# A change to a kernel

A Trainium2 kernel in raw Bass. Each change is traced through the code before it is run; then its result is given, and at the end why.

## The inputs

From the reference program:

~~~python
D_MODEL = 1024
BATCH = 1
SEQ = 256
DEPTH = 1
MLA_HEADS = 8
MLA_Q_RANK = 384
MLA_KV_RANK = 256
MLA_NOPE = 64
MLA_ROPE = 32
MLA_V = 64
MLA_SCALE = 1.0 / math.sqrt(MLA_NOPE + MLA_ROPE)
ROPE_THETA = 10000.0
FOX_HEADS = 8
FOX_DIM = 64
FOX_SCALE = 1.0 / math.sqrt(FOX_DIM)
D_FF = 2816
CONV_WIDTH = 3
BLOCK_Q = 128
EPS = 1e-6
N_ADA = 6
IN_SPLITS = (
    MLA_Q_RANK,
    MLA_KV_RANK,
    MLA_ROPE,
    FOX_HEADS * FOX_DIM,
    FOX_HEADS * FOX_DIM,
    FOX_HEADS * FOX_DIM,
    FOX_HEADS,
    D_MODEL,
    D_MODEL,
)
D_IN = sum(IN_SPLITS)
IN_OFFSETS = tuple(int(v) for v in np.cumsum(IN_SPLITS)[:-1])
D_MIX = D_MODEL
D_CONV = D_MIX // 2
D_ATTN = D_MIX - D_CONV
CONV_GROUPS = 8
HEAD_DIM = 64
V_DIM = 2 * HEAD_DIM
N_HEADS = D_ATTN // V_DIM
Q_WIDTH = N_HEADS * 2 * HEAD_DIM
D_IN_2 = 3 * D_CONV + 2 * Q_WIDTH + N_HEADS * V_DIM
Q_BLOCK = 128
N_EXPERT_GROUPS = 4
EXPERTS_PER_GROUP = 8
TOP_K = 2
D_EXPERT = D_MODEL // 2
_drawn_inputs = setup_inputs
def setup_inputs(seed=0):
    out = dict(first_inputs(seed))
    for name, value in second_inputs(seed + 1).items():
        if name != "x":
            out[name + "_2"] = value
    return out
def setup_inputs(seed=0):
    import zlib
    import numpy as np
    out = dict(_drawn_inputs(seed))
    spreads = {}
    factors = {'q_norm_g': 3.365,
     'kv_norm_g': 2.671,
     'conv_b': 3.641,
     'q_norm_g_2': 2.728,
     'k_norm_g_2': 3.502,
     'lambda_k2_2': 3.998,
     'conv_out_g_2': 11.115,
     'attn_subln_g_2': 12.358,
     'ffn_norm_g_2': 5.17}
    for name, (base, spread) in spreads.items():
        noise = np.random.default_rng([zlib.crc32(name.encode()), seed]).standard_normal(out[name].shape)
        drawn = base * np.exp(spread * noise) if base else spread * noise
        out[name] = __import__('jax').numpy.asarray(drawn.astype(out[name].dtype))
    for name, factor in factors.items():
        out[name] = (out[name] * factor).astype(out[name].dtype)
    return out
~~~

## The kernel

This version passes the check below. Parts that the changes do not touch are left out, as marked.

~~~python
import math
from contextlib import ExitStack
import numpy as np
import concourse.bass as bass
from concourse import mybir
F32 = mybir.dt.float32
F32R = mybir.dt.float32r
I32 = mybir.dt.int32
ALU = mybir.AluOpType
ACT = mybir.ActivationFunctionType
AX_X = mybir.AxisListType.X
P = 128
SEQ = 256
TT = SEQ // P
D = 1024
KD = D // P
EPS = 1e-6
# ... lines 18 to 29 left out
D_CONV = 512
# ... lines 31 to 40 left out
CHUNK = 2 * 520
CHUNKS = 4
ROW = {}
# ... lines 44 to 52 left out
XT_BASE = {0: 0, 1: 4, 2: 4 + KD, 4: 4 + 3 * KD}
SQ_BASE = {0: 0, 1: KD, 2: 2 * KD}
IN_BASE = {0: 0, 1: KD, 3: 2 * KD}
# ... lines 56 to 64 left out
def build(nc, t, out):
    ctx = ExitStack()
    sems = {}
    def S(name):
        if name not in sems:
            sems[name] = ctx.enter_context(nc.semaphore(name))
        return sems[name]
    def sb(name, shape, dt=F32):
        return ctx.enter_context(nc.sbuf_tensor(name, shape, dt))
    with ctx:
        ps = ctx.enter_context(nc.psum_tensor("ps", [P, 8, 512], F32))
        ring = sb("ring", [P, RING1, SLOT])
        work = sb("work", [P, 2 * SLOT])
        with nc.sbuf_tensor("wl", [P, CHUNKS, CHUNK], F32R) as wl:
            pass
        slot6 = sb("slot6", [P, SLOT])
        with nc.sbuf_tensor("wh", [P, CHUNKS, CHUNK], F32R) as wh:
            pass
        slot3 = sb("slot3", [P, SLOT])
        with nc.sbuf_tensor("hL", [P, KD, SEQ], F32R) as hL:
            pass
        slot7a = sb("slot7a", [P, KD * SEQ])
        hH = sb("hH", [P, KD, SEQ], F32R)
        aH = sb("aH", [P, 12, SEQ], F32R)
        aL = sb("aL", [P, 12, SEQ], F32R)
        xT = sb("xT", [P, KD, SEQ])
        wa = sb("wa", [P, 3072])
        wb = sb("wb", [P, 4096])
        wc = sb("wc", [P, 1920])
        colT = sb("colT", [P, 3 * P])
        adaT = sb("adaT", [P, 6 * KD])
        cact = sb("cact", [P, KD])
        c_rows = sb("c_rows", [KD, P])
        scale_m = sb("scale_m", [P, KD])
        scale_f = sb("scale_f", [P, KD])
# ... lines 100 to 105 stand in the diff
        tri, ones = tri_ones[:, 0:P], tri_ones[:, P:2 * P]
        mask = sb("mask", [P, 3 * P])
        minus_half = sb("minus_half", [P, 16])
        invf = sb("invf", [P, HALF])
# ... lines 110 to 114 left out
        ms = sb("ms", [P, 16])
        rstd = sb("rstd", [P, 16])
# ... lines 117 to 122 left out
        nFT = sb("nFT", [HEADS, SEQ])
# ... lines 124 to 132 left out
        rows = wc[:, 0:3 * P].rearrange("p (i n) -> p i n", i=3)
        ada_rows = (wc[:, 3 * P:3 * P + 512], flatE[:, 0:512], wc[:, 3 * P:3 * P + 512])
        x_tok = wa[:, 0:TT * D].rearrange("p (t d) -> p t d", t=TT)
        n_sq = wb[:, 0:KD * SEQ].rearrange("p (k n) -> p k n", k=KD)
        n_t = wb[:, KD * SEQ:2 * KD * SEQ].rearrange("p (k n) -> p k n", k=KD)
        n_row = wc[:, 1152:1152 + SEQ]
        CKQ = Q_RANK + KV_RANK + ROPE
        cqkv = wc[:, 0:TT * CKQ].rearrange("p (t n) -> p t n", t=TT)
# ... lines 141 to 145 left out
        v_tok = wb[:, 3072:4096].rearrange("p (t n) -> p t n", t=TT)
        rope_tmp = wc[:, 1408:1920].rearrange("p (i n) -> p i n", i=2)
        sig = flatE[:, 0:4096].rearrange("p (m n) -> p m n", m=16)
        qT = flatE[:, 4096:6144].rearrange("p (h n) -> p h n", h=HEADS)
# ... lines 150 to 155 stand in the diff
            i = (a - 2 * HEADS) % 4
            return prob[:, i, :] if i < 3 else wa[:, 1024:1024 + 3 * P]
        yF = wb[:, 0:2048].rearrange("p (m n) -> p m n", m=KD)
        conv = flatE[:, 0:2048].rearrange("p (b m n) -> p b m n", b=2, m=4)
        actF = flatE[:, 2048:3072].rearrange("p (b m n) -> p b m n", b=2, m=2)
        q2 = wa[:, 0:1024].rearrange("p (t n) -> p t n", t=TT)
        k2 = wa[:, 1024:2048].rearrange("p (t n) -> p t n", t=TT)
        v2 = wa[:, 2048:3072].rearrange("p (t n) -> p t n", t=TT)
# ... lines 164 to 166 left out
        cz = wb[:, 2048:3072].rearrange("p (m n) -> p m n", m=4)
# ... lines 168 to 172 left out
        squares_junk = wa[:, 1408:1408 + SEQ].rearrange("p (t n) -> p t n", t=TT)
# ... lines 174 to 209 left out
        def rows_of(w, c0, n, k0=0, kn=None):
# ... lines 211 to 213 left out
        def item(name, kn, n, srcs, per_chunk, acc=None):
# ... lines 215 to 242 left out
        for i, acc in enumerate((2, 0, 0, 0)):
# ... lines 244 to 264 left out
        for nm, c, acc in (("q2", 3, 0), ("k2", 4, 2), ("v2", 5, 0), ("xc", 0, 2), ("cg", 2, 0), ("bg", 1, 0)):
# ... lines 266 to 268 left out
        IT = {}
        n_chunk = n_ada = 0
        loaded = [0] * 8
        for i, it in enumerate(items):
# ... lines 273 to 297 left out
        def _(sp):
            def load_rows():
                n_rows = 0
                sp.wait_ge(S("row_steps"), 1)
                def row_dma(r, src, c0=0, n=P):
                    i, p0 = divmod(r, P)
                    k = src.shape[0]
                    sp.dma_start(rows[p0:p0 + k, i, c0:c0 + n], src).then_inc(S("rows_loaded"), 16)
# ... lines 306 to 321 left out
            for i, it in enumerate(items):
                if i == RING1:
                    load_rows()
                if i >= RING1:
                    before = items[i - RING1]
                    if before["chunks"]:
                        sp.wait_ge(S("chunk_low"), before["c1"])
                    else:
                        sp.wait_ge(S("ada_used"), before["ada"])
                for c0, n, src in it["srcs"]:
                    sp.dma_start(slot_view(it)[:, :, c0:c0 + n], src).then_inc(S(f"slot{it['slot']}_loaded"), 16)
            def expert(w, e, c0, n):
                return w[e][:, c0:c0 + n] if isinstance(e, int) else w[bass.ds(e, 1)].rearrange("e p n -> (e p) n")[:, c0:c0 + n]
            def load(i, w, e, k0, kn, width, name):
                sp.dma_start(slot(i)[:, k0 * width:(k0 + kn) * width], expert(w, e, k0 * width, kn * width)).then_inc(S(name), 16)
            def load_half7(dst, e, k0):
                sp.dma_start(dst, expert(w_gate, e, D_EXP * k0, D_EXP * 4)).then_inc(S("slot7_loaded"), 16)
# ... lines 339 to 364 left out
            for i in sorted(last, key=lambda i: last[i]["c1"]):
                sp.wait_ge(S("chunk_low"), last[i]["c1"])
# ... lines 367 to 373 left out
            sp.wait_ge(S("chunk_used"), n_chunk)
# ... lines 375 to 420 left out
        def _(pool):
            chain = [0]
            def link(ins):
                chain[0] += 1
                ins.then_inc(S("pool_chain"), 1)
                pool.wait_ge(S("pool_chain"), chain[0])
# ... lines 427 to 445 left out
            def power(name, n, count=1):
                pool.wait_ge(S(f"{name}_ms"), count)
                nc.gpsimd.tensor_tensor(rstd[:, 0:n], ms[:, 0:n], minus_half[:, 0:n], ALU.pow)\
# ... lines 449 to 452 left out
            power("norm", TT, 3)
            pool.wait_ge(S("norm_ms"), 4)
            nc.gpsimd.tensor_tensor(rstd[:, TT:2 * TT], ms[:, TT:2 * TT], minus_half[:, 0:TT], ALU.pow)\
# ... lines 456 to 461 stand in the diff
                    .then_inc(S("sub_rstd"), 1)
            power("cv", 16)
            power("norm", TT, 5)
        @block.scalar
        def _(act):
            chain = [0]
            def link(ins):
                chain[0] += 1
                ins.then_inc(S("act_chain"), 1)
                act.wait_ge(S("act_chain"), chain[0])
            def split(name, a=0, b=None):
                it = IT[name]
                for ci in range(a, len(it["chunks"]) if b is None else b):
                    c = it["c0"] + ci
                    if ci == 0:
                        act.wait_ge(S(f"slot{it['slot']}_loaded"), it["loaded"])
                    if c >= CHUNKS:
                        act.wait_ge(S("chunk_used"), c - CHUNKS + 1)
                    src, n = raw_chunk(it, ci)
                    nc.scalar.activation(wh[:, c % CHUNKS, 0:n], src, ACT.Copy).then_inc(S("chunk_high"), 1)
            def done(name):
                act.wait_ge(S("chunk_used"), IT[name]["c1"])
# ... lines 484 to 493 left out
            def norm_square(n, k, ready):
                act.wait_ge(S("xT_ready"), ready)
                nc.scalar.activation(n_sq[:, k, :], xT[:, k, :], ACT.Square).then_inc(S("norm_sq"), 1)
# ... lines 497 to 499 left out
            def norm_high(n, shift, k0=0, k1=KD):
                for k in range(k0, k1):
                    act.wait_ge(S("norm_t"), IN_BASE[n] + k + 1)
                    if shift is None:
                        ins = nc.scalar.activation(hH[:, k, :], n_t[:, k, :], ACT.Copy)
                    else:
                        ins = nc.scalar.activation(hH[:, k, :], n_t[:, k, :], ACT.Identity, bias=shift[:, k:k + 1])
                    ins.then_inc(S("norm_high"), 1)
# ... lines 508 to 511 left out
            nc.scalar.activation(trig[:, 4], trig[:, 2], ACT.Sin, scale=0.5).then_inc(S("rope_steps"), 1)
# ... lines 513 to 526 left out
            for i in range(2):
                nc.scalar.activation(fqT[:, 2 * i:2 * i + 2, :].rearrange("p a b -> p (a b)"), ps[:, IT["fq"]["acc"] + i, :],
                                     ACT.Copy, scale=FOX_SCALE).then_inc(S("fq_out"), 1)
# ... lines 530 to 532 left out
            for i in range(2):
                nc.scalar.activation(fkT[:, 2 * i:2 * i + 2, :].rearrange("p a b -> p (a b)"), ps[:, IT["fk"]["acc"] + i, :],
                                     ACT.Copy).then_inc(S("fk_out"), 1)
# ... lines 536 to 549 left out
            def uq_out(i):
                for tt in range(TT):
                    nc.scalar.activation(q_tok[:, tt, 4 * i:4 * i + 4, :].rearrange("p h n -> p (h n)"),
                                         ps[:, IT[f"uq{i}"]["acc"] + tt, 0:384], ACT.Copy).then_inc(S("uq_out"), 1)
            def ukv_out(i):
                for tt in range(TT):
# ... lines 556 to 558 left out
                    nc.scalar.activation(v_tok[:, tt, 256 * i:256 * i + 256].rearrange("p (h n) -> p h n", h=4),
                                         kv[:, :, NOPE:NOPE + VDIM], ACT.Copy).then_inc(S("ukv_out"), 1)
# ... lines 561 to 570 left out
            def gate_out(j):
# ... lines 572 to 574 left out
                for i in range(2):
                    nc.scalar.activation(sig[:, 4 * j + 2 * i:4 * j + 2 * i + 2, :].rearrange("p a b -> p (a b)"),
                                         ps[:, IT[f"g{j}"]["acc"] + i, :], ACT.Copy).then_inc(S("gate_out"), 1)
            split("g1", 0, 2)
            gate_out(0)
            for i in range(4):
                act.wait_ge(S("k_turned"), i + 1)
                nc.scalar.activation(kT[0:QK, 2 * i:2 * i + 2, :].rearrange("p a b -> p (a b)"), ps[0:QK, 6 + i % 2, :],
                                     ACT.Copy).then_inc(S("kT_out"), 1)
# ... lines 584 to 589 left out
            def turn_out(a):
# ... lines 591 to 593 left out
                nc.scalar.activation(pT[:, a % 2, :], ps[:, 4, 0:3 * P], ACT.Copy).then_inc(S("att_pT"), 1)
            def o_high(j):
                act.wait_ge(S("att_pv"), 2 * j + 2)
                nc.scalar.activation(aH[:, (j + 4) % 8, :], ps[:, 5 + j % 2, 0:SEQ], ACT.Copy).then_inc(S("o_high"), 1)
# ... lines 598 to 620 left out
            for m in range(KD):
# ... lines 622 to 624 left out
                nc.scalar.activation(hH[:, m, :], yF[:, m, :], ACT.Copy).then_inc(S("y_high"), 1)
# ... lines 626 to 630 left out
            def conv_first(j):
                done(f"up{j}")
                if j >= 2:
                    act.wait_ge(S("act_f"), j - 1)
# ... lines 635 to 643 left out
            def ff_high(j):
                act.wait_ge(S("act_f"), j + 1)
                if j >= UP_A:
                    act.wait_ge(S("chunk_used"), IT["dn2"]["c1"])
                k = 2 * j if j < UP_A else 2 * (j - UP_A)
                nc.scalar.activation(aH[:, k:k + 2, :], actF[:, j % 2], ACT.Copy).then_inc(S("ff_high"), 1)
# ... lines 650 to 664 left out
            for j in range(UP_A + 2, 11):
                after_up(j - 2, f"up{j}")
            after_up(9, "dn3")
            after_up(10, "dn4")
# ... lines 669 to 679 stand in the diff
            split("xc", 0, 2)
            act.wait_ge(S("k2_out"), 2)
            act.wait_ge(S("q2_ms"), 1)
            nc.scalar.activation(sq2, k2, ACT.Square).then_inc(S("k2_sq"), 1)
# ... lines 684 to 691 stand in the diff
            done("xc")
            for i in range(2):
                nc.scalar.activation(cz[:, 2 * i:2 * i + 2, :].rearrange("p a b -> p (a b)"), ps[:, IT["xc"]["acc"] + i, :],
                                     ACT.Copy).then_inc(S("xc_out"), 1)
            for i in range(2):
                act.wait_ge(S("k2_turned"), i + 1)
                nc.scalar.activation(kT2[:, 2 * i:2 * i + 2, :].rearrange("p a b -> p (a b)"), ps[:, 6 + i, :], ACT.Copy,
                                     scale=colT[:, ROW["kg2"]:ROW["kg2"] + 1]).then_inc(S("kT2_out"), 1)
# ... lines 700 to 705 stand in the diff
            w2c = ROW["conv_w2"]
            def squares_o2(h):
                act.wait_ge(S("o2_out"), h + 1)
                if h:
# ... lines 710 to 713 left out
            def high_o2(h):
                act.wait_ge(S("o2_turned"), h + 1)
                nc.scalar.activation(aH[:, 4 + h, :], ps[:, 5, 256 * (h % 2):256 * (h % 2) + 256], ACT.Copy,
                                     scale=sub8[:, 0:1]).then_inc(S("mix_high"), 1)
            exps(N1)
            exps(N1 + 1)
            for st in range(N2):
# ... lines 721 to 723 left out
                elif 5 <= st < 7:
# ... lines 725 to 746 left out
            for m in range(4):
                act.wait_ge(S("mixF"), m + 1)
                nc.scalar.activation(aH[:, m, :], cy[:, m, :], ACT.Copy).then_inc(S("mix_high"), 1)
# ... lines 750 to 757 left out
            act.wait_ge(S("norm_rstd"), 5)
            for i in range(4):
                hf, tt = divmod(i, 2)
                nc.scalar.activation(hnH[:, tt, 512 * hf:512 * hf + 512], ps[:, 2 * tt + hf, :], ACT.Copy,
                                     scale=rstd[:, tt:tt + 1]).then_inc(S("hn_high"), 1)
# ... lines 763 to 766 left out
            def gather_out(count):
                for i in range(4):
                    act.wait_ge(S("gathered"), count + (i + 1))
                    for kk in range(2):
                        g2 = ROW["ffn_g2"] + 2 * i + kk
                        ins = nc.scalar.activation(xg[:, 2 * i + kk, :], ps[:, 6 + i % 2, SEQ * kk:SEQ * kk + SEQ], ACT.Copy,
                                                   scale=colT[:, g2:g2 + 1])
# ... lines 774 to 777 left out
            with act.Fori(0, n) as p:
                with act.Fori(0, TURNS) as g:
                    turn = p * TURNS + g
                    act.wait_ge(S("put_turned"), turn + 1)
                    nc.scalar.activation(putT.rearrange("p a b -> p (a b)"), ps[:, 5, :], ACT.Copy).then_inc(S("putT_out"), 1)
                    for r in range(2):
# ... lines 784 to 786 left out
                        nc.scalar.activation(eactT.rearrange("p a b -> p (a b)"), ps[:, 2, :], ACT.Copy).then_inc(S("e_actT"), 1)
# ... lines 788 to 793 left out
        def _(pe):
            def mm(o_, l, r, start, stop):
                return nc.tensor.matmul(o_, l, r, start=start, stop=stop, skip_group_check=True)
            def chunk(name, ci, xh, xl, by_token, banks=None, first=True, last=True, ready=None):
                it = IT[name]
                n = it["n"]
                b0 = it["acc"] if banks is None else banks
                main = n if n > 520 else min(n, 512)
                k0, kn = it["chunks"][ci]
                c = it["c0"] + ci
                pe.wait_ge(S("chunk_low"), c + 1)
                for kk in range(kn):
                    k = k0 + kk
                    if ready is not None:
                        pe.wait_ge(S(ready[0]), ready[1][k])
                    st, sp_ = first and k == 0, last and k == it["kn"] - 1
                    h = wh[:, c % CHUNKS, kk * n:(kk + 1) * n]
                    l = wl[:, c % CHUNKS, kk * n:(kk + 1) * n]
                    if by_token:
                        for tt in range(TT):
                            ts = slice(tt * P, tt * P + P)
                            o_ = ps[:, b0 + tt, 0:main]
                            mm(o_, xh[:, k, ts], h[:, 0:main], st, False)
                            mm(o_, xl[:, k, ts], h[:, 0:main], False, False)
                            ins = mm(o_, xh[:, k, ts], l[:, 0:main], False, sp_)
                            if n > main:
                                o_ = ps[:, 4, tt * (n - main):(tt + 1) * (n - main)]
                                mm(o_, xh[:, k, ts], h[:, main:n], st and tt == 0, False)
                                mm(o_, xl[:, k, ts], h[:, main:n], False, False)
                                ins = mm(o_, xh[:, k, ts], l[:, main:n], False, sp_)
                    else:
                        for m in range(n // P):
                            cs = slice(m * P, m * P + P)
                            o_ = ps[:, b0 + m // 2, 256 * (m % 2):256 * (m % 2) + 256]
                            mm(o_, h[:, cs], xh[:, k, :], st and m % 2 == 0, False)
                            mm(o_, h[:, cs], xl[:, k, :], False, False)
                            ins = mm(o_, l[:, cs], xh[:, k, :], False, sp_)
                ins.then_inc(S("chunk_used"), 1)
            def linear(name, xh, xl, by_token, banks=None, first=True, last=True, ready=None):
                for ci in range(len(IT[name]["chunks"])):
                    chunk(name, ci, xh, xl, by_token, banks, first, last, ready)
            def ada_part(third, i):
                it = IT[f"ada{third}{i}"]
                pe.wait_ge(S(f"slot{it['slot']}_loaded"), it["loaded"])
                w = slot_view(it)
                for kk in range(2):
                    k = 2 * i + kk
                    for q in range(4):
                        ins = mm(ps[32 * q:32 * q + 1, 7, :], cact[:, k:k + 1], w[:, kk, 512 * q:512 * q + 512],
                                 k == 0, k == KD - 1)
                ins.then_inc(S("ada_used"), 1)
            def ada_turn(third):
                pe.wait_ge(S("ada_row"), third + 1)
# ... lines 847 to 865 stand in the diff
                    ins = mm(ps[:, bank, c0 + tt * P:c0 + tt * P + P], src[:, tt:tt + 1].to_broadcast([P, P]), ident[:],
                             c0 == 0 and tt == 0, True)
                ins.then_inc(S("norm_bc"), 1)
# ... lines 869 to 876 left out
            for i in range(4):
                for kk in range(2):
                    for tt in range(TT):
                        k = 2 * i + kk
                        ins = nc.tensor.transpose(ps[:, 1 + i, 256 * kk + P * tt:256 * kk + P * tt + P],
# ... lines 882 to 905 left out
            for j in range(5):
                for tt in range(TT):
                    src = cqkv[:, tt, j * P:j * P + P]
# ... lines 909 to 936 left out
            for i in range(4):
                for src, bank, sem, free in ((q_tok, 4, "q_turned", "qT_out"), (k_tok, 6, "k_turned", "kT_out")):
# ... lines 939 to 946 left out
                    ins.then_inc(S(sem), 1)
            def scores(a):
# ... lines 949 to 951 left out
                for tt, (c0, n) in enumerate(((0, P), (P, 2 * P))):
                    o_ = ps[:, 2 + a % 2, c0:c0 + n]
# ... lines 954 to 1009 left out
            linear("of1", aH[:, 4:8], aL[:, 4:8], False)
            y_low = ("y_low", [1] * 4 + [2] * 4)
            pe.wait_ge(S("y_ready"), 2)
            linear("wo0", hH, hL, False, ready=y_low)
            pe.wait_ge(S("y_ready"), 4)
            linear("wo1", hH, hL, False)
            norm_sums(1, 2, 4)
            norm_spread("norm_rstd", 2, rstd, 5)
            for j in range(UP_A):
                if j >= 2:
                    pe.wait_ge(S("act_f"), j - 1)
                linear(f"up{j}", hH, hL, False, ready=("norm_in", [IN_BASE[1] + k + 1 for k in range(KD)]) if j == 0 else None)
            for i in range(3):
                pe.wait_ge(S("ff_low"), 2 * i + 2)
                linear(f"dn{i}", aH[:, 4 * i:4 * i + 4], aL[:, 4 * i:4 * i + 4], False, 4, i == 0, False)
            for j in range(UP_A, 11):
                pe.wait_ge(S("act_f"), j - 1)
                linear(f"up{j}", hH, hL, False)
# ... lines 1028 to 1041 stand in the diff
            mm(ps[:, 4, 0:2], ones, lam[:, 0:2], True, True).then_inc(S("lam_steps"), 1)
            pe.wait_ge(S("k2_out"), 2)
            linear("xc", hH, hL, False)
# ... lines 1045 to 1050 stand in the diff
                            h = 2 * i + hh
                            ins = nc.tensor.transpose(ps[:, bank + i, 256 * hh + P * tt:256 * hh + P * tt + P],
                                                      src[:, tt, h * P:h * P + P], ident[:])
                    ins.then_inc(S(sem), 1)
# ... lines 1055 to 1079 left out
            def values2(h):
# ... lines 1081 to 1086 left out
                mm(ps[:, 6 + h % 2, P:2 * P], pT[:, h % 2, 2 * P:3 * P], v2[:, 1, vs], False, True).then_inc(S("diff_pv"), 1)
            pe.wait_ge(S("v2_out"), 2)
            pe.wait_ge(S("xc_out"), 2)
# ... lines 1090 to 1136 left out
            for i in range(4):
                for j in range(4):
                    k = 4 * (i % 2) + j
                    if i < 2:
                        pe.wait_ge(S("xT_ready"), XT_BASE[4] + max(k + 1, 2))
# ... lines 1142 to 1156 left out
            def gather(turn, first=False):
                pe.wait_ge(S("pick_half"), turn * 2 + 2)
                for i in range(4):
# ... lines 1160 to 1165 left out
                    for kk in range(2):
                        k = 2 * i + kk
                        o_ = ps[:, 6 + i % 2, 256 * kk:256 * kk + 256]
# ... lines 1169 to 1232 left out
        def _(dve):
            chain = [0]
            V = nc.vector
            def link(ins):
                chain[0] += 1
                ins.then_inc(S("dve_chain"), 1)
                dve.wait_ge(S("dve_chain"), chain[0])
            def split(name, a=0, b=None):
                it = IT[name]
                for ci in range(a, len(it["chunks"]) if b is None else b):
                    c = it["c0"] + ci
                    dve.wait_ge(S("chunk_high"), c + 1)
                    src, n = raw_chunk(it, ci)
                    V.tensor_tensor(wl[:, c % CHUNKS, 0:n], src, wh[:, c % CHUNKS, 0:n].bitcast(F32), ALU.subtract)\
                        .then_inc(S("chunk_low"), 1)
            def done(name):
                dve.wait_ge(S("chunk_used"), IT[name]["c1"])
            def mean_sq(dst, src, width, sem):
                V.tensor_scalar(dst, src, 1.0 / width, EPS, ALU.mult, ALU.add).then_inc(S(sem), 1)
            def norm_mean(n, count, bank):
                rows_n = 2 if n == 2 else 1
                dve.wait_ge(S("norm_sum"), count)
                V.tensor_copy(n_row[0:rows_n, :], ps[0:rows_n, bank, 0:SEQ]).then_inc(S("norm_row"), 1)
                dve.wait_ge(S("norm_turned"), count)
                cols = ps[:, bank, SEQ:SEQ + rows_n * TT].rearrange("p (t r) -> p r t", t=TT)
                mean_sq(ms[:, 0:TT], cols[:, 0, :], D, "norm_ms")
                return cols
            def norm_apply(n, bc, scale, shift):
                def low(k):
                    dve.wait_ge(S("norm_high"), IN_BASE[n] + k + 1)
                    if shift is None:
                        ins = V.tensor_tensor(hL[:, k, :], n_t[:, k, :], hH[:, k, :].bitcast(F32), ALU.subtract)
                    else:
                        ins = V.scalar_tensor_tensor(out=hL[:, k, :], in0=n_t[:, k, :], scalar=shift[:, k:k + 1],
                                                     in1=hH[:, k, :].bitcast(F32), op0=ALU.add, op1=ALU.subtract)
                    ins.then_inc(S("norm_in"), 1)
                for k in range(KD):
                    V.scalar_tensor_tensor(out=n_t[:, k, :], in0=xT[:, k, :], scalar=scale[:, k:k + 1], in1=bc,
                                           op0=ALU.mult, op1=ALU.mult).then_inc(S("norm_t"), 1)
                    if k >= 2:
                        low(k - 2)
                low(KD - 2)
                low(KD - 1)
# ... lines 1276 to 1278 left out
            V.memset(wc[:, 0:3 * P + 512], 0.0).then_inc(S("row_steps"), 1)
# ... lines 1280 to 1315 left out
            V.tensor_scalar(trig[:, 4], trig[:, 1], -2.0, 1.0, ALU.mult, ALU.add).then_inc(S("rope_steps"), 1)
# ... lines 1317 to 1320 left out
            def ada_out(third):
                dve.wait_ge(S("ada_turned"), third + 1)
                src = ps[:, 6, :].rearrange("p (s q r) -> p q s r", s=4, q=4)[:, :, :, 0]
                dst = adaT[:, 16 * third:16 * third + 16].rearrange("p (q s) -> p q s", q=4)
# ... lines 1325 to 1333 left out
            dve.wait_ge(S("norm_bc"), 1)
# ... lines 1335 to 1337 left out
            for tt in range(TT):
                V.tensor_copy(cqkv[:, tt, 0:Q_RANK], ps[:, IT["cq"]["acc"] + tt, 0:Q_RANK]).then_inc(S("lat_copied"), 1)
            split("fq", 0, 2)
            done("ckv")
            for tt in range(TT):
                V.tensor_copy(cqkv[:, tt, Q_RANK:CKQ], ps[:, IT["ckv"]["acc"] + tt, 0:CKQ - Q_RANK]).then_inc(S("lat_copied"), 1)
# ... lines 1344 to 1363 left out
            for tt in range(TT):
                V.tensor_copy(fv_tok[:, tt, :], ps[:, IT["fv"]["acc"] + tt, :]).then_inc(S("fv_out"), 1)
            for j in range(5):
                dve.wait_ge(S("lat_high"), min(2 * (j // 2) + 2, 5))
                g = colT[:, ROW["q_g"] + j:ROW["q_g"] + j + 1]
                V.scalar_tensor_tensor(out=aL[:, j, :], in0=ps[:, 4 + j // 2, 256 * (j % 2):256 * (j % 2) + 256], scalar=g,
                                       in1=aH[:, j, :].bitcast(F32), op0=ALU.mult, op1=ALU.subtract).then_inc(S("lat_low"), 1)
            dve.wait_ge(S("logf_steps"), 2)
            V.tensor_tensor(fz[:, 2], fz[:, 0], fz[:, 1], ALU.subtract).then_inc(S("logf_steps"), 1)
# ... lines 1373 to 1412 left out
            def logits_in(a):
# ... lines 1414 to 1420 left out
                src = ps[:, 2 + a % 2, 0:3 * P]
# ... lines 1422 to 1443 left out
            def o_low(j):
                dve.wait_ge(S("o_high"), j + 1)
                V.tensor_tensor(aL[:, (j + 4) % 8, :], ps[:, 5 + j % 2, 0:SEQ], aH[:, (j + 4) % 8, :].bitcast(F32),
                                ALU.subtract).then_inc(S("o_low"), 1)
# ... lines 1448 to 1463 left out
            def o_proj(name, i):
                done(f"{name}{i}")
                for j in range(2):
                    m = 4 * i + 2 * j
                    dve.wait_ge(S("sig_ready"), i + 1 + (2 if name == "of" else 0))
                    src = ps[:, IT[f"{name}{i}"]["acc"] + j, :].rearrange("p (a b) -> p a b", a=2)
                    if name == "om":
                        V.tensor_tensor(yF[:, m:m + 2, :], sig[:, m:m + 2, :], src, ALU.mult).then_inc(S("om_out"), 1)
# ... lines 1472 to 1484 left out
            for i in range(2):
# ... lines 1486 to 1488 left out
                V.tensor_tensor(hL[:, 4 * i:4 * i + 4, :], yF[:, 4 * i:4 * i + 4, :], hH[:, 4 * i:4 * i + 4, :].bitcast(F32),
                                ALU.subtract).then_inc(S("y_low"), 1)
            split("wo1")
            def residual(m, src, scale, sem):
                V.scalar_tensor_tensor(out=xT[:, m, :], in0=src, scalar=scale, in1=xT[:, m, :], op0=ALU.mult, op1=ALU.add)\
                    .then_inc(S(sem), 1)
# ... lines 1495 to 1504 left out
            dve.wait_ge(S("norm_bc"), 2)
            norm_apply(1, ps[:, 5, 0:SEQ], scale_f, adaT[:, SH_F:SH_F + KD])
            def conv_rest(j):
                dve.wait_ge(S("conv_1"), 4 * j + 4)
                for tap, row in ((1, "conv_w1"), (2, "conv_w0")):
                    for m in range(4):
                        tile = 2 * j + m if m < 2 else FT + 2 * j + m - 2
                        src = ps[:, IT[f"up{j}"]["acc"] + m // 2, 256 * (m % 2):256 * (m % 2) + 256 - tap]
# ... lines 1513 to 1518 left out
            def act_mul(j):
# ... lines 1520 to 1522 left out
                V.tensor_tensor(actF[:, j % 2], conv[:, j % 2, 0:2, :], conv[:, j % 2, 2:4, :], ALU.mult).then_inc(S("act_f"), 1)
# ... lines 1524 to 1542 left out
            split(f"up{UP_A + 1}")
            for j in range(UP_A + 2, 11):
                after_up(j - 2, f"up{j}")
            after_up(9, "dn3")
# ... lines 1547 to 1582 stand in the diff
                                rstd[:, 0:n].unsqueeze(2).to_broadcast([P, n, width]), ALU.mult).then_inc(S(sem), 1)
            def mean_o2(h):
                dve.wait_ge(S("sub_sq"), TT * h + TT)
                mean_sq(ms[:, TT * h:TT * h + TT], ssq_o[:, h, :], V2, "sub_ms")
            def norm_o2(h):
                dve.wait_ge(S("sub_rstd"), h + 1)
                v = o2[:, :, h * V2:h * V2 + V2]
                V.tensor_tensor(v, v, rstd[:, TT * h:TT * h + TT].unsqueeze(2).to_broadcast([P, TT, V2]), ALU.mult)\
                    .then_inc(S("sub_n"), 1)
            def low_o2(h):
                dve.wait_ge(S("mix_high"), h + 1)
# ... lines 1594 to 1600 stand in the diff
            tok_norm("q2", q2, qn, HEAD2, 16, "qn")
            split("xc", 0, 2)
            tok_sum("k2", HEAD2, 16)
            split("xc", 2)
            tok_norm("k2", k2, kn, HEAD2, 16, "kn")
            split("cg")
            dve.wait_ge(S("lam_steps"), 3)
            link(V.tensor_tensor(lam[:, 5:6], lam[:, 3:4], lam[:, 2:3], ALU.subtract))
            link(V.tensor_scalar(lam[:, 5:6], lam[:, 5:6], LAM_INIT, None, ALU.subtract))
# ... lines 1610 to 1632 left out
            def taps(tap):
                for m in range(4):
                    dve.wait_ge(S("cy_1"), m + 1)
                    v = cy[:, m, tap:SEQ]
                    col = w2c + 4 * (2 - tap) + m
                    ins = V.scalar_tensor_tensor(out=v, in0=cz[:, m, 0:SEQ - tap], scalar=colT[:, col:col + 1], in1=v,
                                                 op0=ALU.mult, op1=ALU.add)
# ... lines 1640 to 1645 left out
            for st in range(N2):
                h = st // 2
                if st % 2:
                    diff_p(h)
                    dve.wait_ge(S("diff_p"), h + 1)
                if st == N2 - 1:
                    taps(1)
# ... lines 1653 to 1659 stand in the diff
                                        cz[:, 2 * i:2 * i + 2, :], ALU.mult).then_inc(S("cg_out"), 1)
                if st + 2 < N2:
                    logits_in(N1 + st + 2)
                if 1 <= st < 5:
                    split("bg", st - 1, st)
                elif 5 <= st < 7:
# ... lines 1666 to 1679 left out
            done("bg")
            for i in range(2):
                v = cy[:, 2 * i:2 * i + 2, :]
                V.tensor_tensor(v, v, ps[:, IT["bg"]["acc"] + i, :].rearrange("p (a b) -> p a b", a=2), ALU.mult)\
                    .then_inc(S("cy_ready"), 1)
            split("w2o_attn", 2, 3)
            o2_out(N_HEADS2 - 1)
            low_o2(2)
            mean_o2(3)
# ... lines 1689 to 1695 stand in the diff
            for m in range(4):
                V.scalar_tensor_tensor(out=cy[:, m, :], in0=cy[:, m, :],
                                       scalar=colT[:, ROW["conv_out_g2"] + m:ROW["conv_out_g2"] + m + 1],
                                       in1=ps[:, 6 + m // 2, 256 * (m % 2):256 * (m % 2) + 256],
                                       op0=ALU.mult, op1=ALU.mult).then_inc(S("mixF"), 1)
            for m in range(4):
                dve.wait_ge(S("mix_high"), N_HEADS2 + m + 1)
                V.tensor_tensor(aL[:, m, :], cy[:, m, :], aH[:, m, :].bitcast(F32), ALU.subtract).then_inc(S("mix_low"), 1)
            split("w2o_conv", 2)
            done("w2o_conv")
            for m in range(KD):
                V.tensor_tensor(xT[:, m, :], ps[:, m // 2, 256 * (m % 2):256 * (m % 2) + 256], xT[:, m, :], ALU.add)\
                    .then_inc(S("xT_ready"), 1)
            dve.wait_ge(S("row_sq"), 4)
            halves = ssq[:, 0:4].rearrange("p (t h) -> p t h", t=TT)
            link(V.tensor_tensor(ms[:, 0:TT], halves[:, :, 0], halves[:, :, 1], ALU.add))
            mean_sq(ms[:, 0:TT], ms[:, 0:TT], D, "norm_ms")
            def low_tokens(i):
# ... lines 1714 to 1717 left out
                V.scalar_tensor_tensor(out=hnL[:, tt, cs], in0=y_acc[:, tt, cs], scalar=rstd[:, tt:tt + 1],
                                       in1=hnH[:, tt, cs].bitcast(F32), op0=ALU.mult, op1=ALU.subtract).then_inc(S("hn_low"), 1)
            dve.wait_ge(S("norm_rstd"), 5)
# ... lines 1721 to 1741 left out
            V.tensor_tensor(sel, etmp.unsqueeze(2).to_broadcast([P, TT, GROUPS, EPG]), gw, ALU.mult).then_inc(S("sel"), 1)
            V.tensor_tensor(ed, m2, m1, ALU.subtract).then_inc(S("e_shift"), 1)
            V.tensor_tensor(gtmp, gl, wide(gmax, GROUPS), ALU.subtract).then_inc(S("g_shift"), 1)
# ... lines 1745 to 1793 left out
            with dve.Fori(0, n) as p:
                with dve.Fori(0, TURNS) as g:
                    turn = p * TURNS + g
                    for r in range(2):
# ... lines 1798 to 1806 left out
                        for i in range(4):
# ... lines 1808 to 1811 left out
                            V.tensor_tensor(v, v, ps[:, 6 + i % 2, :], ALU.add).then_inc(S("y_sum"), 1)
                V.tensor_scalar(slot_no[:], slot_no[:], float(CAP), None, ALU.add).then_inc(S("slot_next"), 1)
# ... lines 1814 to 1840 left out
~~~

## The check

Each version is built for the chip and then run in the instruction-level simulator with its race detector on. The run must end, and the outputs must be finite and agree with the reference within bounds. A version can fail by a data race, a semaphore race, a deadlock, NaN or inf, wrong values, a read of memory that it has not written, or a refusal by the build. The simulator fills memory that was never written with NaN and refuses most reads of bytes that still belong to an earlier tile.

## Change 1, to the kernel above

~~~diff
--- before.py
+++ after.py
@@ -100,6 +100,8 @@
         scale_2 = sb("scale_2", [P, KD])
         gain_sq = sb("gain_sq", [P, KD, 2])
         r12 = sb("r12", [P, TT])
+        r12_sq = sb("r12_sq", [P, TT])
+        eps_r = sb("eps_r", [P, TT])
         ssq_o = sb("ssq_o", [P, N_HEADS2, TT])
         ident = sb("ident", [P, P])
         tri_ones = sb("tri_ones", [P, 2 * P])
@@ -150,6 +152,7 @@
         kT = flatE[:, 6144:8192].rearrange("p (h n) -> p h n", h=HEADS)
         prob = wc[:, 0:1152].rearrange("p (b n) -> p b n", b=3)
         pT = wc[:, 1152:1920].rearrange("p (b n) -> p b n", b=2)
+        r12_sq_b = wc[:, 1408:1408 + SEQ]
         def prob_of(a):
             if a < 2 * HEADS:
                 return prob[:, a % 3, :]
@@ -456,6 +459,11 @@
                 .then_inc(S("norm_rstd"), 1)
             power("q2", 16)
             power("k2", 16)
+            pool.wait_ge(S("r12_out"), 1)
+            for i in range(2):
+                pool.wait_ge(S("xc_out"), i + 1)
+                nc.gpsimd.tensor_tensor(cz[:, 2 * i:2 * i + 2, :], cz[:, 2 * i:2 * i + 2, :],
+                                        r12_sq_b.unsqueeze(1).to_broadcast([P, 2, SEQ]), ALU.mult).then_inc(S("xc_scaled"), 1)
             for h in range(N_HEADS2):
                 pool.wait_ge(S("sub_ms"), h + 1)
                 nc.gpsimd.tensor_tensor(rstd[:, TT * h:TT * h + TT], ms[:, TT * h:TT * h + TT], minus_half[:, 0:TT], ALU.pow)\
@@ -669,11 +677,14 @@
             split("dn5")
             split("q2", 0, 2)
             for k in range(KD):
+                act.wait_ge(S("xT_ready"), XT_BASE[2] + k + 1)
+                nc.scalar.activation(hH[:, k, :], xT[:, k, :], ACT.Copy, scale=scale_2[:, k:k + 1]).then_inc(S("norm_high"), 1)
                 norm_square(2, k, XT_BASE[2] + k + 1)
             split("q2", 2)
-            norm_high(3, None)
             split("k2")
             split("v2", 0, 2)
+            act.wait_ge(S("norm_bc"), 4)
+            nc.scalar.activation(r12_sq_b, ps[:, 7, SEQ:2 * SEQ], ACT.Copy).then_inc(S("r12_out"), 1)
             act.wait_ge(S("q2_out"), 2)
             nc.scalar.activation(sq2, q2, ACT.Square).then_inc(S("q2_sq"), 1)
             split("v2", 2)
@@ -684,8 +695,10 @@
             split("xc", 2)
             split("cg", 0, 2)
             done("v2")
+            act.wait_ge(S("norm_r12"), 1)
             for tt in range(TT):
-                nc.scalar.activation(v2[:, tt, :], ps[:, IT["v2"]["acc"] + tt, :], ACT.Copy).then_inc(S("v2_out"), 1)
+                nc.scalar.activation(v2[:, tt, :], ps[:, IT["v2"]["acc"] + tt, :], ACT.Copy, scale=r12[:, tt:tt + 1])\
+                    .then_inc(S("v2_out"), 1)
             act.wait_ge(S("lam_steps"), 2)
             nc.scalar.activation(lam[:, 2:4], ps[:, 4, 0:2], ACT.Exp).then_inc(S("lam_steps"), 1)
             split("cg", 2)
@@ -700,6 +713,8 @@
             N2 = 2 * N_HEADS2
             def turn_out2(h):
                 act.wait_ge(S("diff_turned"), h + 1)
+                if h == 0:
+                    act.wait_ge(S("xc_scaled"), 2)
                 if h >= 2:
                     act.wait_ge(S("diff_pv"), h - 1)
                 nc.scalar.activation(pT[:, h % 2, :], ps[:, 4, 0:3 * P], ACT.Copy).then_inc(S("diff_pT"), 1)
@@ -847,19 +862,24 @@
                 for s in range(4):
                     ins = nc.tensor.transpose(ps[:, 6, s * P:s * P + P], ada_rows[third][:, s * P:s * P + P], ident[:])
                 ins.then_inc(S("ada_turned"), 1)
-            def norm_sums(n, count, bank):
+            def norm_totals(n, bank):
                 rows_n = 2 if n == 2 else 1
                 for k in range(KD):
                     pe.wait_ge(S("norm_sq"), SQ_BASE[n] + k + 1)
                     ins = mm(ps[0:rows_n, bank, 0:SEQ], gain_sq[:, k, :] if n == 2 else ones[:, 0:1], n_sq[:, k, :],
                              k == 0, k == KD - 1)
                 ins.then_inc(S("norm_sum"), 1)
+            def norm_columns(n, count, bank):
+                rows_n = 2 if n == 2 else 1
                 pe.wait_ge(S("norm_row"), count)
                 for tt in range(TT):
                     c0 = SEQ + rows_n * tt
                     ins = nc.tensor.transpose(ps[:, bank, c0:c0 + rows_n], n_row[0:rows_n, tt * P:tt * P + P],
                                               ident[0:rows_n, 0:rows_n])
                 ins.then_inc(S("norm_turned"), 1)
+            def norm_sums(n, count, bank):
+                norm_totals(n, bank)
+                norm_columns(n, count, bank)
             def norm_spread(ready, count, src, bank, c0=0):
                 pe.wait_ge(S(ready), count)
                 for tt in range(TT):
@@ -1028,14 +1048,35 @@
             for i in range(3, 6):
                 pe.wait_ge(S("ff_low"), min(2 * i + 2, 11))
                 k = 4 * (i - 3)
-                linear(f"dn{i}", aH[:, k:k + 4], aL[:, k:k + 4], False, 4, False, i == 5)
-            pe.wait_ge(S("act_f"), 11)
-            norm_sums(2, 3, 2)
-            norm_spread("norm_rstd", 3, rstd, 3)
-            norm_spread("norm_r12", 1, r12, 3, SEQ)
-            linear("q2", hH, hL, True, ready=("norm_in", [IN_BASE[3] + k + 1 for k in range(KD)]))
-            pe.wait_ge(S("xT_ready"), XT_BASE[4])
-            linear("k2", hH, hL, True)
+                if i < 5:
+                    linear(f"dn{i}", aH[:, k:k + 4], aL[:, k:k + 4], False, 4, False, False)
+            it = IT["dn5"]
+            pe.wait_ge(S("chunk_low"), it["c1"])
+            for m in range(KD):
+                o_ = ps[:, 4 + m // 2, 256 * (m % 2):256 * (m % 2) + 256]
+                for kk in range(2):
+                    h = wh[:, (it["c0"] + kk) % CHUNKS, m * P:m * P + P]
+                    l = wl[:, (it["c0"] + kk) % CHUNKS, m * P:m * P + P]
+                    mm(o_, h, aH[:, 8 + kk, :], False, False)
+                    mm(o_, h, aL[:, 8 + kk, :], False, False)
+                    ins = mm(o_, l, aH[:, 8 + kk, :], False, kk == 1)
+                    if m == KD - 1:
+                        ins.then_inc(S("chunk_used"), 1)
+                if m % 2 and m < KD - 1:
+                    ins.then_inc(S("down_bank"), 1)
+            in_2 = ("norm_in", [IN_BASE[3] + k + 1 for k in range(KD)])
+            chunk("q2", 0, hH, hL, True, ready=in_2)
+            chunk("q2", 1, hH, hL, True, ready=in_2)
+            chunk("q2", 2, hH, hL, True, ready=in_2)
+            norm_totals(2, 6)
+            chunk("q2", 3, hH, hL, True, ready=in_2)
+            norm_columns(2, 3, 6)
+            chunk("k2", 0, hH, hL, True)
+            chunk("k2", 1, hH, hL, True)
+            norm_spread("norm_rstd", 3, rstd, 7)
+            norm_spread("norm_r12", 1, r12_sq, 7, SEQ)
+            chunk("k2", 2, hH, hL, True)
+            chunk("k2", 3, hH, hL, True)
             pe.wait_ge(S("q2_out"), 2)
             linear("v2", hH, hL, True)
             pe.wait_ge(S("lam_steps"), 1)
@@ -1045,6 +1086,9 @@
             pe.wait_ge(S("lam_steps"), 3)
             for src, bank, ready, sem in ((qn, 4, "qn", "q2_turned"), (kn, 6, "kn", "k2_turned")):
                 pe.wait_ge(S(ready), 1)
+                if bank == 6:
+                    pe.wait_ge(S("xT_ready"), XT_BASE[4])
+                    pe.wait_ge(S("r12_out"), 1)
                 for i in range(2):
                     for hh in range(2):
                         for tt in range(TT):
@@ -1547,36 +1591,59 @@
             after_up(10, "dn4")
             split("dn5")
             split("q2", 0, 2)
-            done("dn5")
+            def low_2(k):
+                dve.wait_ge(S("norm_high"), IN_BASE[3] + k + 1)
+                V.scalar_tensor_tensor(out=hL[:, k, :], in0=xT[:, k, :], scalar=scale_2[:, k:k + 1],
+                                       in1=hH[:, k, :].bitcast(F32), op0=ALU.mult, op1=ALU.subtract).then_inc(S("norm_in"), 1)
             for m in range(KD):
+                if m == KD - 2:
+                    done("dn5")
+                elif m % 2 == 0:
+                    dve.wait_ge(S("down_bank"), m // 2 + 1)
                 residual(m, ps[:, 4 + m // 2, 256 * (m % 2):256 * (m % 2) + 256], adaT[:, G_F + m:G_F + m + 1], "xT_ready")
-            cols = norm_mean(2, 3, 2)
-            split("q2", 2, 3)
+                if m >= 1:
+                    low_2(m - 1)
+            low_2(KD - 1)
+            split("q2", 2)
+            split("k2", 0, 1)
+            dve.wait_ge(S("norm_sum"), 3)
+            V.tensor_copy(n_row[0:2, :], ps[0:2, 6, 0:SEQ]).then_inc(S("norm_row"), 1)
+            dve.wait_ge(S("norm_turned"), 3)
+            cols = ps[:, 6, SEQ:SEQ + 2 * TT].rearrange("p (t r) -> p r t", t=TT)
+            mean_sq(ms[:, 0:TT], cols[:, 0, :], D, "norm_ms")
+            split("k2", 1, 2)
             dve.wait_ge(S("norm_rstd"), 3)
             link(V.tensor_tensor(ssq[:, 0:TT], cols[:, 1, :], rstd[:, 0:TT], ALU.mult))
             link(V.tensor_tensor(ssq[:, 0:TT], ssq[:, 0:TT], rstd[:, 0:TT], ALU.mult))
             mean_sq(ms[:, TT:2 * TT], ssq[:, 0:TT], D, "norm_ms")
-            split("q2", 3)
+            dve.wait_ge(S("norm_ms"), 4)
+            V.scalar_tensor_tensor(out=eps_r[:], in0=ms[:, 0:TT], scalar=EPS, in1=ms[:, TT:2 * TT], op0=ALU.mult, op1=ALU.mult)
             dve.wait_ge(S("norm_rstd"), 4)
-            V.tensor_tensor(r12[:], rstd[:, 0:TT], rstd[:, TT:2 * TT], ALU.mult).then_inc(S("norm_r12"), 1)
+            link(V.tensor_tensor(r12[:], rstd[:, 0:TT], rstd[:, TT:2 * TT], ALU.mult))
+            V.tensor_tensor(r12_sq[:], r12[:], r12[:], ALU.mult).then_inc(S("norm_r12"), 1)
+            def tok_out(name, dst):
+                done(name)
+                for tt in range(TT):
+                    V.tensor_copy(dst[:, tt, :], ps[:, IT[name]["acc"] + tt, :]).then_inc(S(f"{name}_out"), 1)
+            tok_out("q2", q2)
+            split("k2", 2)
             dve.wait_ge(S("norm_bc"), 4)
-            norm_apply(3, ps[:, 3, SEQ:2 * SEQ], scale_2, None)
             for k in range(KD):
                 V.scalar_tensor_tensor(out=xT[:, k, :], in0=xT[:, k, :], scalar=colT[:, ROW["fin_g"] + k:ROW["fin_g"] + k + 1],
-                                       in1=ps[:, 3, 0:SEQ], op0=ALU.mult, op1=ALU.mult).then_inc(S("xT_ready"), 1)
+                                       in1=ps[:, 7, 0:SEQ], op0=ALU.mult, op1=ALU.mult).then_inc(S("xT_ready"), 1)
             V.tensor_scalar(qg8[:], colT[:, ROW["qg2"]:ROW["qg2"] + 1], HEAD2 ** -0.5, None, ALU.mult)
             V.tensor_scalar(sub8[:], colT[:, ROW["subln"]:ROW["subln"] + 1], 1.0 - LAM_INIT, None, ALU.mult)
             lr = colT[:, ROW["lam"]:ROW["lam"] + 4].rearrange("p (a b) -> p a b", b=2)
             V.tensor_tensor(lam[:, 0:2], lr[:, :, 0], lr[:, :, 1], ALU.mult).then_inc(S("lam_steps"), 1)
-            split("k2")
-            def tok_out(name, dst):
-                done(name)
+            def mean_sq_of(dst, src, n, width, sem):
                 for tt in range(TT):
-                    V.tensor_copy(dst[:, tt, :], ps[:, IT[name]["acc"] + tt, :]).then_inc(S(f"{name}_out"), 1)
+                    ins = V.tensor_scalar(dst[:, n * tt:n * tt + n], src[:, n * tt:n * tt + n], 1.0 / width, eps_r[:, tt:tt + 1],
+                                          ALU.mult, ALU.add)
+                ins.then_inc(S(sem), 1)
             def tok_sum(name, width, n):
                 dve.wait_ge(S(f"{name}_sq"), 1)
                 link(V.tensor_reduce(ms[:, 0:n], sq2.rearrange("p t (h n) -> p (t h) n", n=width), AX_X, ALU.add))
-                mean_sq(ms[:, 0:n], ms[:, 0:n], width, f"{name}_ms")
+                mean_sq_of(ms, ms, n // TT, width, f"{name}_ms")
             def tok_norm(name, src, dst, width, n, sem):
                 dve.wait_ge(S(f"{name}_rstd"), 1)
                 V.tensor_tensor(dst.rearrange("p t (h n) -> p (t h) n", n=width), src.rearrange("p t (h n) -> p (t h) n", n=width),
@@ -1594,7 +1661,6 @@
                 V.scalar_tensor_tensor(out=aL[:, 4 + h, :], in0=ps[:, 5, 256 * (h % 2):256 * (h % 2) + 256], scalar=sub8[:, 0:1],
                                        in1=aH[:, 4 + h, :].bitcast(F32), op0=ALU.mult, op1=ALU.subtract)\
                     .then_inc(S("mix_low"), 1)
-            tok_out("q2", q2)
             tok_sum("q2", HEAD2, 16)
             split("v2")
             tok_out("k2", k2)
@@ -1653,7 +1719,7 @@
                     taps(2)
                 if st == 4:
                     done("cg")
-                    dve.wait_ge(S("xc_out"), 2)
+                    dve.wait_ge(S("xc_scaled"), 2)
                     for i in range(2):
                         V.tensor_tensor(cz[:, 2 * i:2 * i + 2, :],
                                         ps[:, IT["cg"]["acc"] + i, :].rearrange("p (a b) -> p a b", a=2),
@@ -1689,7 +1755,7 @@
             norm_o2(3)
             split("w2o_attn", 3)
             dve.wait_ge(S("cv_sum"), 1)
-            mean_sq(ms[:, 0:16], ps[:, 6, 0:16], D_CONV // 8, "cv_ms")
+            mean_sq_of(ms, ps[:, 6, :], 8, D_CONV // 8, "cv_ms")
             low_o2(3)
             split("w2o_conv", 0, 2)
             dve.wait_ge(S("cv_bc"), 1)
~~~

### Trace

1. The hunks, in order.
 - New SBUF r12_sq, eps_r, each [P, 2].
 - View r12_sq_b = wc[:, 1408:1664].
 - Pool scales cz by r12_sq_b: waits r12_out and xc_out, increments xc_scaled.
 - ACT writes hH from xT with scale_2 in place of norm_high(3), writes r12_sq_b from ps bank 7, scales v2 by r12, and holds turn_out2(0) for xc_scaled.
 - PE splits norm_sums, reorders dn5 by m with down_bank, moves the norm banks to 6 and 7, and holds the kn transposes.
 - DVE interleaves residual and low_2, computes eps_r and r12_sq, and moves tok_out q2, the mean squares and the xc_scaled wait.

2. Is the algebra kept? The second normalisation input was xT·scale_2·r12 per token. Now hH/hL carry xT·scale_2 without r12, so q2, k2, v2, xc, cg and bg lack a factor r12. v2 is scaled by r12. q2 and k2 are normalised per head with eps, so mean(q²)·r12²+eps becomes mean(q²)+eps/r12². eps_r = EPS·ms1·ms2, where rstd = ms^-0.5, so 1/r12² = ms1·ms2. That agrees. xc meets cg and bg as a product of three, followed by a group norm over 64 channels.

3. Does that triple product keep its factors? The DVE multiplies cz by cg, the taps shift tokens, and the result is multiplied by bg. The product xc·cg inside the convolution needs r12² at its own token: Pool multiplies cz by r12_sq_b per token. bg, applied after the taps at the output token, lacks one r12, and the group norm uses eps_r per token: mean_sq_of(ms, ps[:, 6, :], 8, ...) covers columns 8·tt to 8·tt+8, sixteen in all. That restores the missing r12 exactly. The factors are consistent.

4. Does mean_sq_of index properly? For q2, n = 16 and n // TT = 8, layout (t h), 8 per token. ms is used in place with `eps_r[:, tt:tt + 1]`, a [P,1] scalar on DVE, legal. The increment is on the second instruction only; DVE completes in FIFO order, so the first is finished by then. The tok_sum link precedes it. eps_r itself is written with no increment, but r12's `link` later on the same queue waits for a later instruction, so eps_r is complete well before use.

5. Does eps_r read fresh ms? `dve.wait_ge(S("norm_ms"), 4)` covers both mean_sq writes: count 3 is the first, 4 the second. Pool reads ms for rstd concurrently, read against read. ms is rewritten by tok_sum("q2") after norm_rstd 4. The r12 link orders r12_sq's read. norm_r12 follows r12_sq and, through the link, r12; ACT's `norm_r12` wait covers v2's scale.

6. Order of norm_high and norm_in. ACT's new loop writes hH[k] and increments norm_high, with IN_BASE[3] = 16; the old norm_high(3) gave the same eight. norm_in gets eight from low_2. hH's old readers were the up matmuls; done("dn5") no longer precedes the hH write for k = 0, but xT_ready there follows down_bank 1, an increment by a PE matmul after all up linears. PE completes in order, so hH and hL are free. xT reaches ACT under xT_ready 2's base + k + 1.

7. low_2(m-1) waits on ACT for k = m-1, which waits for xT_ready XT_BASE[2]+m, given by residual m-1. No cycle arises. ACT's split("q2",0,2) before it needs chunk_used c-3: q2 chunks 0 and 1 follow dn5's two chunks. dn5 evidently has two chunks, one kk each (n = 1024). q2 chunks 0 and 1 occupy the two other slots, needing dn4's chunks used. PE releases those before dn5. `split("q2", 2)` then waits for dn5's slots, released at m = 7. That works.

8. dn5 banks and counters. m = 0..7 use banks 4 to 7; down_bank rises at m = 1, 3, 5, so 1, 2, 3. At m = 7, kk = 0 and kk = 1 each increment chunk_used, total 2. DVE waits down_bank 1, 2, 3 for m = 0, 2, 4 and done for 6. PE writes bank 6 or 7 while DVE reads bank 4: different banks. start is False throughout, with the bits set by dn0. Chunk order: the h of kk = 0 is last read at m = 7, kk = 0, so its increment is sound. dn5 uses aH[8+kk]; k = 4·2 = 8. ff_low is waited for at min(12, 11) = 11. That agrees.

9. PE then writes q2 in acc banks. From the acc sequence "q2", 0 and "k2", 2, "v2", 0, q2 is in banks 0, 1 and k2 in 2, 3. Up projections used those or similar banks earlier; the removed `pe.wait_ge(S("act_f"), 11)` protected reads of up10's banks. q2's first matmul waits for norm_in 17, from low_2(0), which follows act_mul(10) and after_up(10) on the DVE queue. ACT's reads fed act_f 11, and ff_low 11 follows act_f 11. It closes.

10. norm_totals(2, 6) writes bank 6 while DVE's residual read m = 4, 5 from bank 6. PE gets there after chunk q2 2, whose ready waits run over k up to norm_in 24, as chunk 2 with presumably two k each covers k = 4, 5, so norm_in 22: low_2(5), issued after residual 6. Bank 6 was read by residuals 4 and 5, so free. If instead a chunk had fewer k, norm_totals also waits on norm_sq for all k, needing xT_ready of m = 7. n_sq's squares for k = 7 depend on residual 7, so it closes either way.

11. Do n_sq squares deadlock? ACT's loop interleaves norm_square after hH; ACT then split("q2", 2). PE chunk q2 2 needs chunk_low from DVE's split("q2", 2), after low_2(7). DVE waits norm_sum 3, after split k2 0: k2 chunk 0 reuses q2 0's slot, already used. PE norm_totals comes after q2 2. DVE split("q2",2) covers chunks 2 and 3 without needing PE beyond dn5 via ACT. norm_row 3 then lets norm_columns run after q2 3. k2 chunk 1 needs q2 1 used. norm_spread waits norm_rstd 3 after k2 1: DVE split k2 1 precedes it. norm_rstd 4, norm_r12, then tok_out q2 needs q2's chunk_used, done already. split k2 2 needs ACT's chunk_high; ACT runs split("k2") whole: slots of q2 2 and q2 3, fine. split("v2",0,2) on ACT needs k2 0 and k2 1 used; fine. ACT then waits norm_bc 4, and PE gives that after k2 1. No cycle.

12. The norm_spread banks. Bank 7, columns 0 to 255 with start at c0 = 0, tt = 0, then 256 to 511 with start False: after the first clear, their bits are clear, so they overwrite. Bank 7's prior reader, residual 6 and 7, precedes norm_sq 24. norm_spread increments norm_bc twice, 3 then 4. Is ACT's read of bank 7 in conflict with DVE's fin_g reads of bank 7? ACT waits norm_bc 4 and copies ps[:, 7, SEQ:2*SEQ], incrementing r12_out. DVE waits norm_bc 4 and runs eight scalar_tensor_tensor with in1 = ps[:, 7, 0:SEQ]. Both are released by the same count.

13. Does anything else separate those two reads? DVE before the wait runs split("k2", 2), which needs ACT's chunk_high for k2 2 and 3; ACT before its wait runs split("k2") and split("v2", 0, 2), two chunks of wh copies, with chunk_used waits on k2 0 and 1. DVE then has no wait on r12_out; ACT has no wait on xT_ready XT_BASE[4]. Nothing orders ACT's copy against the eight DVE reads. The Trainium skill's PSUM page states that ScalarE and VectorE reading one bank and quadrant together raise PSUM_COLLISION, reads against reads included, at disjoint columns too. In the old code the bank 3 readers, norm_apply and fin_g, were both on DVE, so no second engine existed.

14. Could timing separate them? norm_bc 4 is given by PE after norm_r12, which DVE issues before tok_out("q2") and split("k2", 2); ACT finishes its splits about then. The windows are close: DVE does two 512-wide copies and two splits, ACT one 256-wide copy. ACT may well complete first, but the order is not enforced. Whether the race detector flags unordered reads of one bank depends on its treatment of read pairs.

15. Remaining places. r12_sq_b is wc 1408:1664; cqkv and rope_tmp are earlier uses, and pT[1] starts at 1152+384 = 1536, so pT[0] (1152:1536) and pT[1] overlap it; turn_out2(0) waits xc_scaled 2. prob ends at 1152. Pool waits for r12_out and xc_out, both ACT increments, and cz's later reader DVE waits xc_scaled 2. kn transposes in banks 6 and 7 wait r12_out and xT_ready. cz lies in wb 2048:3072, overlapping n_t, and n_sq is wb 0:2048; no clash. Pool touches SBUF alone. Pool's `power` for k2 precedes the scaling and sub waits follow; no cycle.

16. Forecast: the arithmetic, counters and waits hold. The one unprotected access is bank 7, read by ACT and DVE after the same norm_bc 4 with no order between them, a bank conflict under the stated rule. A data race report is the likeliest outcome; a pass remains possible if the two reads do not meet.

Verdict before the run: it fails with a data race (chance of passing: 35 in 100).

### Result

The version failed with a data race.

~~~text
PsumBankConflict: PSUM bank conflict (core 0): Activation READ(ps) and the earlier DVE READ(ps) both use PSUM bank 7, partitions 0-31, and nothing orders them: the earlier instruction is DVE instruction #526 and engine Activation is only synchronized with DVE instructions through #514.
Prior Instruction I-7202 : DVE TensorScalarPtr out=[dt.float32@xT_set+1792:[[2048, 128], [1, 256]]] in=[dt.float32@xT_set+1792:[[2048, 128], [1, 256]], dt.float32@colT_set+76:[[384, 128], [1, 1]], dt.float32@ps_set+3584:[[4096, 128], [1, 256]]] op0=AluOpType.mult reverse0=False op1=AluOpType.mult reverse1=False apply_transpose=False is_tensor_scalar_addr=False is_scalar_tensor_tensor=True is_tensor_tensor_scan=False negate_second_output=False  update:S[xT_ready]++1
Current Instruction I-1393 : ACT Activation wait:S[norm_bc]>=4 out=[dt.float32@wc_set+1408:[[1920, 128], [1, 256]]] in=[dt.float32@ps_set+3840:[[4096, 128], [1, 256]], 0, 1, 0] func=ActivationFunctionType.Copy  update:S[r12_out]++1
~~~

## Trying a fix

Step 13 found it: ACT's r12_out copy (I-1393) and DVE's fin_g product (I-7202, DVE #526) both read bank 7 after norm_bc 4; ACT knows DVE only through #514. DVE must wait for r12_out before those products; ACT's copy already precedes Pool's scaling.

~~~diff
--- before.py
+++ after.py
@@ -1629,4 +1629,5 @@
             split("k2", 2)
             dve.wait_ge(S("norm_bc"), 4)
+            dve.wait_ge(S("r12_out"), 1)
             for k in range(KD):
                 V.scalar_tensor_tensor(out=xT[:, k, :], in0=xT[:, k, :], scalar=colT[:, ROW["fin_g"] + k:ROW["fin_g"] + k + 1],
~~~

All eight fin_g reads of bank 7 now follow ACT's only read of it. No cycle appears: ACT's copy needs k2 chunks 0 and 1 used and norm_bc 4, and DVE has supplied norm_r12 and every k2 split before the new wait. The count 1 is the only increment of r12_out. The remaining risk is a second fault hidden by the stop, in left-out views or in the rescaled convolution; the printed counters and arithmetic look consistent. Chance of passing: 84 in 100.

The patched version passed the check.

The run confirms that the added wait clears the conflict and builds no deadlock; it was not run on a chip. The patch cures this pair, giving up overlap: eight `fin_g` products and the later DVE work wait behind ACT's copy. "ACT's only read of it" holds only for this stage: `kT2_out` reads bank 7 later. The k2 chunk counts rest partly on left-out lists. No other printed place needs the wait.

## Why change 1 failed

The rule that decides the case is on the Trainium skill's PSUM page: two engines may not access one bank and 32-partition quadrant at once, reads against reads and disjoint columns included. Before the change `norm_apply(3, ps[:, 3, SEQ:2 * SEQ], ...)` and the `fin_g` loop both ran on DVE, so its queue kept the reads apart.

On a chip the order is likewise unenforced; overlapping reads would raise the collision error and mostly return wrong data.

The trace in hindsight. The forecast was right. Steps 12 and 13 decided it.

Step 10 is false in its fallback, "so it closes either way": `norm_totals` waits for `norm_sq` one k at a time, so its first matmul into bank 6 waits only for `SQ_BASE[2] + 1`, which does not follow residuals 4 and 5. The order holds by chunk 2's own waits: `norm_in` 22, and `chunk_low`, which DVE raises for that chunk in `split("q2", 2)` after every residual. The 24 that the step also names for that chunk is the count for k = 7.

Step 14 left open whether the check flags an unordered pair of reads; the message settles that it does. Step 16 is wrong that a pass remains possible if the two reads do not meet: the message reports the missing order ("nothing orders them"), not a meeting in time.

Steps 7 and 10 rest on left-out chunk lists ("evidently", "presumably"), and step 9 on left-out lines of `after_up`, `act_mul` and the accumulator banks. The patched version passed, so no second fault showed behind the first.

To carry over. When a change leaves two accesses to one PSUM bank and quadrant on different engines, check that a wait or a chain of waits orders them, even when both are reads of disjoint columns; the single queue that ordered them is gone.
